# A change to a kernel

A Trainium2 kernel in raw Bass. Each change is traced through the code before it is run; then its result is given, and at the end why.

## The inputs

From the reference program:

~~~python
D_MODEL = 1024
BATCH = 1
SEQ = 256
DEPTH = 1
A_HEADS = 8
A_HEAD_DIM = 64
A_WIDTH = A_HEADS * A_HEAD_DIM
DILATED_PATTERNS = ((128, 1), (512, 4), (2048, 16))
BAND_BLOCK = 128
B_HEADS = 4
QK_NOPE_DIM = 128
QK_ROPE_DIM = 64
QK_HEAD_DIM = QK_NOPE_DIM + QK_ROPE_DIM
V_HEAD_DIM = 128
Q_LORA_RANK = 256
KV_LORA_RANK = 256
B_WIDTH = B_HEADS * V_HEAD_DIM
ROPE_THETA = 10000.0
Q_BLOCK = 128
MIX_WIDTH = A_WIDTH + B_WIDTH
IN_PROJ_WIDTH = 3 * A_WIDTH + Q_LORA_RANK + KV_LORA_RANK + QK_ROPE_DIM
NUM_BUCKETS = 32
MAX_DISTANCE = 2048
N_EXPERTS = 32
TOP_K = 4
D_FF = D_MODEL
SWIGLU_LIMIT = 7.0
SWIGLU_ALPHA = 1.702
EXPERT_BLOCK = 256
RMS_EPS = 1e-6
kernel_name = 'hybrid_dilated_mla_moe_block'
_drawn_inputs = setup_inputs
def setup_inputs(seed: int = 0) -> dict:
    key = jax.random.key(seed)
    ks = jax.random.split(key, 20)
    f32 = jnp.float32
    def nrm(k, shape, scale):
        return jax.random.normal(k, shape, f32) * scale
    def gain(k, shape):
        return 1.0 + 0.02 * jax.random.normal(k, shape, f32)
    L = DEPTH
    return {
        'x': nrm(ks[0], (BATCH, SEQ, D_MODEL), 1.0),
        'attn_norm_g': gain(ks[1], (L, D_MODEL)),
        'w_in': nrm(ks[2], (L, D_MODEL, IN_PROJ_WIDTH), D_MODEL ** -0.5),
        'a_q_norm_g': gain(ks[3], (L, A_HEAD_DIM)),
        'a_k_norm_g': gain(ks[4], (L, A_HEAD_DIM)),
        'rel_bias': nrm(ks[5], (NUM_BUCKETS, A_HEADS), 0.5),
        'q_a_norm_g': gain(ks[6], (L, Q_LORA_RANK)),
        'w_q_b': nrm(ks[7], (L, Q_LORA_RANK, B_HEADS * QK_HEAD_DIM), Q_LORA_RANK ** -0.5),
        'kv_a_norm_g': gain(ks[8], (L, KV_LORA_RANK)),
        'w_kv_b': nrm(ks[9], (L, KV_LORA_RANK, B_HEADS * (QK_NOPE_DIM + V_HEAD_DIM)), KV_LORA_RANK ** -0.5),
        'b_q_norm_g': gain(ks[10], (L, QK_HEAD_DIM)),
        'b_k_norm_g': gain(ks[11], (L, QK_HEAD_DIM)),
        'w_out': nrm(ks[12], (L, MIX_WIDTH, D_MODEL), MIX_WIDTH ** -0.5),
        'ffn_norm_g': gain(ks[13], (L, D_MODEL)),
        'router_w': nrm(ks[14], (L, D_MODEL, N_EXPERTS), D_MODEL ** -0.5),
        'router_b': nrm(ks[15], (L, N_EXPERTS), 0.01),
        'w_gate_up': nrm(ks[16], (L, N_EXPERTS, D_MODEL, 2 * D_FF), D_MODEL ** -0.5),
        'b_gate_up': nrm(ks[17], (L, N_EXPERTS, 2 * D_FF), 0.02),
        'w_down': nrm(ks[18], (L, N_EXPERTS, D_FF, D_MODEL), D_FF ** -0.5),
        'b_down': nrm(ks[19], (L, N_EXPERTS, D_MODEL), 0.02),
    }
def setup_inputs(seed=0):
    import zlib
    import numpy as np
    out = dict(_drawn_inputs(seed))
    spreads = {}
    factors = {'attn_norm_g': 3.108,
     'a_q_norm_g': 2.935,
     'a_k_norm_g': 6.662,
     'q_a_norm_g': 4.427,
     'b_q_norm_g': 3.984,
     'b_k_norm_g': 4.424,
     'b_gate_up': 5.194,
     'b_down': 21.341,
     'kv_a_norm_g': 3.209,
     'ffn_norm_g': 2.863,
     'router_b': 10.185}
    for name, (base, spread) in spreads.items():
        noise = np.random.default_rng([zlib.crc32(name.encode()), seed]).standard_normal(out[name].shape)
        drawn = base * np.exp(spread * noise) if base else spread * noise
        out[name] = jnp.asarray(drawn.astype(out[name].dtype))
    for name, factor in factors.items():
        out[name] = (out[name] * factor).astype(out[name].dtype)
    return out
~~~

## The kernel

This version passes the check below. Parts that the changes do not touch are left out, as marked.

~~~python
from contextlib import ExitStack
import numpy as np
import concourse.bass as bass
from concourse import mybir
F32 = mybir.dt.float32
BF16 = mybir.dt.bfloat16
I32 = mybir.dt.int32
ALU = mybir.AluOpType
ACT = mybir.ActivationFunctionType
AX = mybir.AxisListType.X
P = 128
SEQ, D = 256, 1024
TT = SEQ // P
KD = D // P
HALF = 512
# ... lines 16 to 22 left out
EXPERTS, TOP_K, FF = 32, 4, 1024
LIMIT, ALPHA = 7.0, 1.702
EPS = 1e-6
BUCKETS, MAX_DIST = 32, 2048
NEG = -1e30
LOW = -3e38
SLOT = 64
# ... lines 30 to 33 left out
NCHUNK, DCHUNK = 4, 2
def constants():
    eye = np.eye(P, dtype=np.float32)
    iota = np.tile(np.arange(1, 65, dtype=np.float32), (P, 1))
    before = np.triu(np.ones((P, P), np.float32), 1)
# ... lines 39 to 42 left out
    ang = np.arange(SEQ, dtype=np.float32)[:, None] * inv[None, :]
    cos, sin = np.cos(ang).astype(np.float32), np.sin(ang).astype(np.float32)
    cc = np.concatenate([cos, cos], 1).reshape(TT, P, ROPE).transpose(1, 0, 2).reshape(P, TT * ROPE)
    ss = np.concatenate([-sin, sin], 1).reshape(TT, P, ROPE).transpose(1, 0, 2).reshape(P, TT * ROPE)
    row = np.arange(P, dtype=np.float32)[:, None]
    slot_expert = np.tile(np.arange(EXPERTS, dtype=np.float32), (P, 1))
    eye3 = np.tile(np.eye(EXPERTS, dtype=np.float32), (4, 1))
    c_all = np.concatenate([eye, iota, eye3, causal, cc, ss, np.zeros((P, 128), np.float32), before, ones, row, slot_expert], 1)
    d = 255 - np.arange(384)
    df = np.maximum(d, 1).astype(np.float32)
    half = BUCKETS // 2
    log_b = half + (np.log(df / half) / np.float32(np.log(MAX_DIST / half)) * half).astype(np.int32)
    bucket = np.where(d < half, np.maximum(d, 0), np.minimum(log_b, BUCKETS - 1))
# ... lines 56 to 58 left out
    c_rel = np.concatenate([onehot, np.tile(lnc, (BUCKETS, 1))], 1)
    return np.ascontiguousarray(c_all, np.float32), np.ascontiguousarray(c_rel, np.float32)
C_SMALL = P + 64 + EXPERTS
C_ALL_W = C_SMALL + 2 * P + TT * ROPE * 2 + 128 + 2 * P + 1 + EXPERTS
class Steps:
    def __init__(self, sem, names):
        self.sem, self.names, self.next = sem, list(names), 0
        assert len(set(self.names)) == len(self.names)
    def at(self, name):
        return self.names.index(name) + 1
    def done(self, name, instruction):
# ... lines 70 to 75 stand in the diff
    with ExitStack() as ctx:
        def sb(name, shape, dt=F32):
            return ctx.enter_context(nc.sbuf_tensor(name, shape, dt))
        def sem(name):
            return ctx.enter_context(nc.semaphore(name))
        ring = sb("ring", [P, 2 * KD * 2 * FF])
# ... lines 82 to 87 stand in the diff
        work = sb("work", [P, 4352])
        ident = sb("ident", [P, P])[:, :]
        iota = sb("iota", [P, 64])[:, :]
        eye3 = sb("eye3", [P, EXPERTS])[:, :]
        b_gu = sb("b_gu", [P, HALF])[:, :]
# ... lines 93 to 97 left out
        onehot = sb("onehot", [P, 2, SLOT])
# ... lines 99 to 108 left out
        GT, y_flat, xe_flat, sel_flat, selG_flat, hT, gu_flat = (wcut(n) for n in (256, 1024, 1024, 256, 256, 512, 1024))
        assert w0 == 4352
        y_sb = y_flat.rearrange("p (h n) -> p h n", h=2)
        xeT = xe_flat.rearrange("p (k j) -> p k j", k=KD)
        sel = sel_flat.rearrange("p (t j) -> p t j", t=TT)
        selG = selG_flat.rearrange("p (t j) -> p t j", t=TT)
        g_sb, u_sb = gu_flat[:, 0:512], gu_flat[:, 512:1024]
        sqw = work[:, 0:1280]
        zeros = y_flat[:, 0:HALF]
# ... lines 118 to 121 left out
        hT_last = xe_flat[:, 0:512]
        w_router = hT[:, 0:256].rearrange("p (k e) -> p k e", k=KD)
        k_rot = hT[:, 256:384].rearrange("p (t r) -> p t r", t=TT)
        gq_rope, gk_rope = hT[:, 384:448], hT[:, 448:512]
# ... lines 126 to 128 left out
        before, ones = gu_flat[:, 640:768], gu_flat[:, 768:896]
# ... lines 130 to 132 left out
        def chunks_of(g, chunks=NCHUNK, groups=GROUPS):
# ... lines 134 to 170 left out
        mixT = [late[:, 6144 + t * D:6144 + (t + 1) * D].rearrange("p (k t) -> p k t", k=KD) for t in range(TT)]
        h2T = [flat.rearrange("p (k t) -> p k t", k=KD) for flat in (xe_flat, y_flat)]
# ... lines 173 to 203 left out
        rel_pos = [rcut(TT) for _ in range(2)]
        slot_gate = [rcut(TT) for _ in range(2)]
# ... lines 206 to 213 left out
        tdist = R[0:EXPERTS, 400:400 + MORE]
        tlow = R[0:EXPERTS, 440:440 + MORE]
        table = R[:, 480:480 + 3 * MORE]
        pairs = R[:, 560:561]
# ... lines 218 to 223 stand in the diff
        jobs += [(n, "act", n) for n in ("pC0", "pE0", "pK0")]
        jobs += [(f"xT1{g}", "dve", f"xT1{g}") for g in range(2)] + [(n, "act", n) for n in ("pC1", "pE1", "pK1")]
        jobs += [("gB", "dve", "gB"), ("cT0", "dve", "cT0")]
# ... lines 227 to 238 left out
        place_of = {(t, h): (n, j) for n, (t, hs) in heads_of.items() for j, h in enumerate(hs)}
        jobs += [(n, "dve", f"s{t}h{hs[-1]}") for n, (t, hs) in heads_of.items()]
# ... lines 241 to 247 left out
        ps_gate, ps_up, ps_a, ps_b = (bank[(len(jobs) + n) % 8] for n in range(4, 8))
        jobs += [(n, "dve", n if n[:4] != "rank" else f"posr{n[4]}") for n in tail]
        tail_done = ("oP00", "oP10", "hT00", "oP01", "hT10", "hT01", "oP11a", "lg0", "oP11b", "rank0", "oP11", "hT11", "lg1", "rank1")
        job_at = {n: i for i, (n, _, _) in enumerate(jobs)}
        def bank_of(name):
            return bank[bank_at[job_at[name]]]
        gate_of, up_of, down_of = (ps_gate, ps_a), (ps_up, ps_b), (ps_up, ps_a)
        y_acc = [[bank_of(f"oP{t}{h}") for h in range(2)] for t in range(TT)]
        pe_steps, dve_steps, act_steps, pool_steps = sem("pe_steps"), sem("dve_steps"), sem("act_steps"), sem("pool_steps")
        def first_home(k):
            ps, k0 = (ps_gate, 0) if k < 2 else (ps_a, 2) if k < 6 else (ps_b, 6)
            return ps, (k - k0) * PAIR
        PE = Steps(pe_steps, list(first_done) + [n for n, _, _ in jobs[:-len(tail)] if n not in first_done] + list(tail_done) + ["cnt", "cum", "gateT", "table"])
# ... lines 261 to 289 left out
        POOL = Steps(pool_steps,
                     ["half", "px0", "px1"]
# ... lines 292 to 294 left out
        ld = {n: sem("ld_" + n) for n in ("x0", "x0b", "x1", "g_attn", "gains", "ident", "const", "wCK0", "wCK1", "wCK2", "wCK3", "wCK4", "wCK6", "wQ", "wV", "lora", "rel", "small", "wout0", "wout1",
                                          "bias_a", "b_gu", "b_dn", "gain_pk")}
        st_rev, st_bias = sem("st_rev"), sem("st_bias")
# ... lines 298 to 304 stand in the diff
        xet_first_done, xet_first_ready = sem("xet_first_done"), sem("xet_first_ready")
        gu_first, gu_half = sem("gu_first"), sem("gu_half")
        gt_done, gt_ready = sem("gt_done"), sem("gt_ready")
        gate_ready, up_ready, upgate_ready = sem("gate_ready"), sem("up_ready"), sem("upgate_ready")
# ... lines 309 to 316 stand in the diff
            return t[:, c * (KD // NCHUNK):(c + n) * (KD // NCHUNK), :]
        def gu_dram(e, c, n=1):
# ... lines 319 to 326 stand in the diff
            return DN[b][:, c * (KD // DCHUNK):(c + 1) * (KD // DCHUNK), :]
        SLABS = ((0, 1), (1, 1), (2, 1), (3, 1), (4, 2), (6, 2))
        block = ctx.enter_context(nc.Block())
        @block.sync
        def _(sp):
            w_rows = w_in[0].rearrange("(k p) n -> p k n", p=P)
            w_out_rows = w_out[0].rearrange("(k p) n -> p k n", p=P)
            sp.dma_start(xs[:, 0, 0:HALF], x[0, 0:P, 0:HALF]).then_inc(ld["x0"], 16)
            sp.dma_start(xs[:, 0, HALF:D], x[0, 0:P, HALF:D]).then_inc(ld["x0b"], 16)
            for k, n in SLABS:
                sp.dma_start(w_ce[:, k:k + n], w_rows[:, k:k + n, C_COL:IN_W]).then_inc(ld[f"wCK{k}"], 16)
                sp.dma_start(w_k[:, k:k + n], w_rows[:, k:k + n, 512:1024]).then_inc(ld[f"wCK{k}"], 16)
                if k == 4:
                    sp.dma_start(xs[:, 1, :], x[0, P:SEQ, :]).then_inc(ld["x1"], 16)
            sp.dma_start(iota, c_all[:, P:P + 64]).then_inc(ld["const"], 16)
            sp.dma_start(eye3, c_all[:, P + 64:C_SMALL]).then_inc(ld["const"], 16)
            sp.dma_start(gu_flat[:, 0:C_ALL_W - C_SMALL], c_all[:, C_SMALL:]).then_inc(ld["const"], 16)
# ... lines 344 to 347 left out
            for j in range(4):
                sp.dma_start(b_raw[j * EXPERTS:(j + 1) * EXPERTS, :], b_gate_up[0][:, j * HALF:(j + 1) * HALF]).then_inc(ld["b_gu"], 16)
            sp.dma_start(w_out_sb[0], w_out_rows[:, :, 0:HALF]).then_inc(ld["wout0"], 16)
            sp.dma_start(w_out_sb[1], w_out_rows[:, :, HALF:D]).then_inc(ld["wout1"], 16)
            for g, done in ((3, "pE1"), (0, "pK1"), (1, "pQ1")):
                sp.wait_ge(pe_steps, PE.at(done))
                for c in chunks_of(g):
                    sp.dma_start(fill(GU[0], c), gu_dram(0, c)).then_inc(gu_loaded[0][c], 16)
            for g in range(GROUPS):
                if g == 0:
                    sp.wait_ge(dve_steps, DVE.at("max12"))
                if g == 2:
                    sp.wait_ge(pe_steps, PE.at("pV1"))
                    for c in chunks_of(2):
                        sp.dma_start(fill(GU[0], c), gu_dram(0, c)).then_inc(gu_loaded[0][c], 16)
                    sp.wait_ge(pe_steps, PE.at("vB1"))
                for c in chunks_of(g):
                    sp.dma_start(fill(GU[1], c), gu_dram(1, c)).then_inc(gu_loaded[1][c], 16)
            def first_down(b, c, k0, n):
                sp.dma_start(dn_fill(b, c)[:, k0:k0 + n, :], dn_dram(b, c)[:, k0:k0 + n, :]).then_inc(dn_loaded[b], 16)
# ... lines 368 to 386 left out
            def expert(slot):
                if isinstance(slot, int):
                    return slot
                return sp.value_load(slot_e[0:1, bass.ds(slot, 1)], min_val=0, max_val=EXPERTS - 1)
            def fetch_first():
                e = [expert(b + 2) for b in range(2)]
                for c in range(NCHUNK):
                    sp.wait_ge(gu_first, c + 1)
                    sp.dma_start(fill(GU[0], c)[:, 0:1, :], gu_dram(e[0], c)[:, 0:1, :]).then_inc(gu_half, 16)
                    sp.wait_ge(gu_used, c + 1)
                    sp.dma_start(fill(GU[0], c)[:, 1:2, :], gu_dram(e[0], c)[:, 1:2, :]).then_inc(gu_loaded[0][c - c % 2], 16)
                for c in range(NCHUNK):
                    sp.wait_ge(gu_used, NCHUNK + c + 1)
                    sp.dma_start(fill(GU[1], c), gu_dram(e[1], c)).then_inc(gu_loaded[1][c - c % 2], 16)
                for n in range(2 * DCHUNK):
                    b, c = n // DCHUNK, n % DCHUNK
                    sp.wait_ge(dn_used, n + 1)
                    sp.dma_start(dn_fill(b, c), dn_dram(e[b], c)).then_inc(dn_loaded[b], 16)
            def fetch(i, fine):
                e = [expert(i * 2 + (b + 2)) for b in range(2)]
                m = 1 if fine else 2
                for b in range(2):
                    for c in range(0, NCHUNK, m):
                        sp.wait_ge(gu_used, i * (2 * NCHUNK) + (b * NCHUNK + c + m))
                        sp.dma_start(fill(GU[b], c, m), gu_dram(e[b], c, m)).then_inc(gu_loaded[b][c - c % 2], 16)
                for b in range(2):
                    if fine:
                        for c in range(DCHUNK):
                            sp.wait_ge(dn_used, i * (2 * DCHUNK) + (b * DCHUNK + c + 1))
                            sp.dma_start(dn_fill(b, c), dn_dram(e[b], c)).then_inc(dn_loaded[b], 16)
                    else:
                        sp.wait_ge(dn_used, i * (2 * DCHUNK) + (b + 1) * DCHUNK)
# ... lines 419 to 433 stand in the diff
            sp.wait_ge(dve_steps, DVE.at("main_e"))
            with sp.Fori(1, FINE) as i:
                fetch(i, True)
# ... lines 437 to 448 stand in the diff
                n = job_at[name]
                last_here = [m for m in range(n) if bank_at[m] == bank_at[n]][-1:]
                for m in last_here:
                    _, engine, step = jobs[m]
# ... lines 453 to 460 left out
            keep_busy(HALF)
            keep_busy(3 * P)
            pe.wait_ge(ld["ident"], 16)
            pe.wait_ge(ld["g_attn"], 16)
            b = begin("gA")
            PE.done("gA", nc.tensor.transpose(b[:, 0:8], gr_a, ident[0:8, 0:8]))
            def turn_in(t):
                pe.wait_ge(ld[f"x{t}"], 16)
                for g in range(2):
# ... lines 470 to 472 left out
                    for j in range(4):
                        last = nc.tensor.transpose(b[:, j * P:(j + 1) * P], xs[:, t, (4 * g + j) * P:(4 * g + j + 1) * P], ident)
# ... lines 475 to 480 left out
            def latent(t):
                pe.wait_ge(dve_steps, DVE.at(f"cT{t}"))
                for name, k0, w, n0, n in (("qba", 0, wqb, 0, 384), ("qbb", 0, wqb, 384, 384), ("kva", 2, wkvb, 0, 512), ("kvb", 2, wkvb, 512, 512)):
                    b = begin(f"{name}{t}")
                    for k in range(2):
                        last = nc.tensor.matmul(b[:, 0:n], cT[:, k0 + k, t * P:(t + 1) * P], w[:, k, n0:n0 + n], start=k == 0, stop=k == 1)
                    PE.done(f"{name}{t}", last)
            def slab(t, k0, n, banks):
                pe.wait_ge(ld[f"wCK{k0}"], 32)
                for k in range(k0, k0 + n):
                    if k % 4 == 0:
                        pe.wait_ge(dve_steps, DVE.at(f"xT{t}{k // 4}"))
                    for name, w in ((f"pC{t}", w_ce[:, k, 0:CE_HALF]), (f"pE{t}", w_ce[:, k, CE_HALF:CE_W]), (f"pK{t}", w_k[:, k, :])):
                        last = nc.tensor.matmul(banks[name][:, 0:w.shape[-1]], xT[:, k, t * P:(t + 1) * P], w, start=k == 0, stop=k == KD - 1)
# ... lines 495 to 575 left out
            for g in range(3):
                pe.wait_ge(pool_steps, POOL.at(f"n0{g}"))
# ... lines 578 to 589 left out
            for g in range(6):
                if g < 2:
                    pe.wait_ge(pool_steps, POOL.at(f"n1{g}"))
                else:
                    pe.wait_ge(dve_steps, DVE.at(f"n1{g}"))
                turn(f"P1{g}", [prob[1][:, 2 * g + j // 2, (j % 2) * P:(j % 2 + 1) * P] for j in range(4)])
            def turned(h, kt):
# ... lines 597 to 630 left out
            def logits(t, ks, b):
                for k in ks:
                    if k % 4 == 0:
                        pe.wait_ge(dve_steps, DVE.at(f"hT{t}{k // 4}"))
# ... lines 635 to 662 left out
            def gather_first(blocks, t):
                for k in blocks:
                    ps, at = first_home(k)
                    last = nc.tensor.matmul(ps[:, at:at + PAIR], hn[:, t, k * P:(k + 1) * P], sel[:, t, :], start=False, stop=t == TT - 1,
                                            skip_group_check=True)
# ... lines 668 to 679 left out
            nc.tensor.matmul(ps_gate[:, 2 * PAIR:4 * PAIR], ident, hn[:, 0, 0:SEQ], start=False, stop=True, skip_group_check=True)
# ... lines 681 to 684 left out
            def scatter():
                for t in range(TT):
                    for h in range(2):
                        nc.tensor.matmul(y_acc[t][h][:, :], GT[:, t * P:(t + 1) * P], y_sb[:, h, :],
                                         start=False, stop=False, skip_group_check=True)
            def add_bias(b):
                for u, ps in enumerate((gate_of[b], up_of[b])):
                    for h in range(2):
                        rows = slice((2 * u + h) * EXPERTS, (2 * u + h + 1) * EXPERTS)
                        nc.tensor.matmul(ps[64 * h:64 * h + 64, :], onehot[rows, b, :], b_gu[rows, :], start=False, stop=False,
                                         tile_position=(rows.start, 64 * h))
            def half_columns(w, h):
                return w.rearrange("p (q h c) -> p q h c", h=2, c=4)[:, :, h, :]
            def gate_up_rows(b, rows):
                for k in rows:
                    for u, ps in enumerate((gate_of[b], up_of[b])):
                        for h in range(2):
                            last = nc.tensor.matmul(ps[64 * h:64 * h + 64, :], xeT[:, k, b * SLOT:(b + 1) * SLOT],
                                                    half_columns(GU[b][:, k, u * FF:(u + 1) * FF], h),
                                                    start=k == 0, stop=k == KD - 1)
                return last
            def gate_up_piece(b, c):
                gate_up_rows(b, range(c * KD // NCHUNK, (c + 1) * KD // NCHUNK)).then_inc(gu_used, 1)
            def gate_up(i, b, pieces, fine=False):
                for c in pieces:
                    if c % 2 == 0:
                        pe.wait_ge(gu_loaded[b][c], i * 32 + 16 if fine else (i + 4) * 16)
                    pe.wait_ge(xet_ready, i * 2 + (1 if c < NCHUNK // 2 else 2))
                    gate_up_piece(b, c)
            def gate_up_first(b, pieces):
                for c in pieces:
                    pe.wait_ge(gu_loaded[b][c], 16)
                    pe.wait_ge(xet_ready, 1 if c < NCHUNK // 2 else 2)
                    if b == 0:
                        gate_up_rows(0, range(2 * c, 2 * c + 1)).then_inc(gu_first, 1)
                        gate_up_rows(0, range(2 * c + 1, 2 * c + 2)).then_inc(gu_used, 1)
                    else:
# ... lines 722 to 728 stand in the diff
                pe.wait_ge(h_ready, n + 1)
                for c in range(4):
                    last = nc.tensor.transpose(ps_gate[:, c * P:(c + 1) * P], g_sb[:, c * P:(c + 1) * P], ident)
                last.then_inc(t_done, 1)
            def place_rows(i):
                pe.wait_ge(sel_ready, i * 2 + 1)
                pe.wait_ge(up_ready, i * 2 + 2)
                for t in range(TT):
                    last = nc.tensor.transpose(ps_b[:, t * P:(t + 1) * P], selG[:, t, :], ident)
                last.then_inc(gt_done, 1)
            def down(b):
                for c in range(DCHUNK):
# ... lines 741 to 747 stand in the diff
                pe.wait_ge(hT_ready, i * 2 + 1)
                pe.wait_ge(dn_loaded[0], dn_count)
                down(0)
                turn_hidden(i * 2 + 1)
                pe.wait_ge(gt_ready, i + 1)
                pe.wait_ge(sel_ready, i * 2 + 2)
                gather(range(0, 4)).then_inc(xet_done, 1)
                gather(range(4, KD)).then_inc(xet_done, 1)
                pe.wait_ge(hT_ready, i * 2 + 2)
# ... lines 757 to 759 left out
                down(1)
            def first_pair():
# ... lines 762 to 766 left out
                gate_up_rows(0, range(1, 2)).then_inc(gu_used, 1)
# ... lines 768 to 777 left out
                for t in range(TT):
                    last = nc.tensor.transpose(gate_ps[:, t * P:(t + 1) * P], gate[:, t, :], ident)
# ... lines 780 to 788 left out
                turn_hidden(0)
# ... lines 790 to 792 left out
                place_rows(0)
                down_both(0, 64)
            def pair_of_experts(i, fine):
                gate_up(i, 0, range(0, 2), fine)
                pe.wait_ge(onehot_ready, i * 2 + 1)
                add_bias(0)
                gate_up(i, 0, range(2, 4), fine)
                pe.wait_ge(y_ready, i * 2 + 1)
                gate_up(i, 1, range(0, 2), fine)
                pe.wait_ge(onehot_ready, i * 2 + 2)
                add_bias(1)
                turn_hidden(i * 2)
                gate_up(i, 1, range(2, 4), fine)
                scatter()
                place_rows(i)
                down_both(i, i * 32 + 64 if fine else (i + 7) * 16)
            cnt_ps, cum_ps, table_ps = ps_b[0:EXPERTS, 0:1], ps_b[0:EXPERTS, 8:9], ps_b[:, 64:64 + 3 * MORE]
            gate_ps = ps_a[0:EXPERTS, 0:SEQ]
            pe.wait_ge(act_steps, ACTS.at("b_gu"))
            def last_pair(i):
                gate_up_last(i, 0, range(0, 2))
                pe.wait_ge(onehot_ready, i * 2 + 1)
                add_bias(0)
# ... lines 816 to 846 stand in the diff
            turns_less = pe.value_load(turns[0:1, 0:1], min_val=EXPERTS // 2 - 1, max_val=(EXPERTS + MAX_MORE) // 2 - 1)
            with pe.Fori(1, FINE + 1) as i:
                pair_of_experts(i, True)
# ... lines 850 to 864 stand in the diff
                act.wait_ge(act_steps, ACTS.at(name))
            act.dma_start(ident, c_all[:, 0:P]).then_inc(ld["ident"], 16)
            act.dma_start(gr_a, attn_norm_g[0].rearrange("(k p) -> k p", p=P)).then_inc(ld["g_attn"], 16)
            def square_x(t):
# ... lines 869 to 871 left out
                ACTS.done(f"sqx{t}", nc.scalar.activation(sq[:, 0:D], xs[:, t, :], ACT.Square, scale=float(D) ** -0.5, accum_out=r_x[:, t:t + 1]))
                own(f"sqx{t}")
            square_x(0)
            act.dma_start(rel_tab, c_rel[:, :]).then_inc(ld["rel"], 16)
# ... lines 876 to 889 left out
            def scaled(name, o, n, r):
                act.wait_ge(pe_steps, PE.at(name))
                ACTS.done(name, nc.scalar.activation(o, bank_of(name)[:, 0:n], ACT.Copy, scale=r))
# ... lines 893 to 911 left out
            act.dma_start(bias_a, bass.AP(dram_bias, P - 1, [[A_HEADS * 384 - 1, P], [384, A_HEADS], [1, SEQ]])).then_inc(ld["bias_a"], 16)
# ... lines 913 to 934 left out
            def copied(name, o, i):
# ... lines 936 to 940 left out
            for t in range(TT):
                cols = slice(t * P, (t + 1) * P)
# ... lines 943 to 962 left out
            for u in range(2):
                for h in range(2):
                    for part in range(2):
                        rows = slice((2 * u + h) * EXPERTS, (2 * u + h + 1) * EXPERTS)
# ... lines 967 to 971 left out
            def square(t, g):
                act.wait_ge(dve_steps, DVE.at(f"oP{t}{g}"))
                half = slice(g * HALF, (g + 1) * HALF)
                ACTS.done(f"sq2_{t}{g}", nc.scalar.activation(hn[:, t, half], xs[:, t, half], ACT.Square, scale=float(D) ** -0.5,
                                                              accum_out=ss_2[:, t, g:g + 1]))
            def normalise(t):
                own(f"sq2_{t}1")
                act.wait_ge(pool_steps, POOL.at(f"p2{t}"))
                ACTS.done(f"hn{t}", nc.scalar.activation(hn[:, t, :].rearrange("p (k q) -> p k q", k=KD), xs[:, t, :].rearrange("p (q k) -> p k q", k=KD),
                                                         ACT.Copy, scale=r_2[:, t:t + 1]))
# ... lines 982 to 996 left out
            nc.scalar.activation(GT[0:EXPERTS, :], ps_a[0:EXPERTS, 0:SEQ], ACT.Copy).then_inc(y_ready, 1)
# ... lines 998 to 1000 left out
            def turned_hidden(n, o):
                act.wait_ge(t_done, n + 1)
                nc.scalar.activation(o, ps_gate[:, :], ACT.Copy).then_inc(hT_ready, 1)
            def rows_placed(i):
                act.wait_ge(gt_done, i + 1)
                nc.scalar.activation(GT, ps_b[:, 0:SEQ], ACT.Copy).then_inc(gt_ready, 1)
            def expert_rows(b, n):
                act.wait_ge(dn_used, (n + 1) * DCHUNK)
                for h in range(2):
                    last = nc.scalar.activation(y_sb[64 * b:64 * b + 64, h, :], down_of[b][64 * h:64 * h + 64, :], ACT.Copy)
                last.then_inc(y_ready, 1)
            def pair_of_experts(i):
                sigmoid(0, i * 2)
                turned_hidden(i * 2, hT)
                sigmoid(1, i * 2 + 1)
                rows_placed(i)
                expert_rows(0, i * 2)
                turned_hidden(i * 2 + 1, hT)
# ... lines 1019 to 1037 stand in the diff
            with act.Fori(1, turns_less) as i:
                pair_of_experts(i)
            last_pair(turns_less)
        @block.vector
        def _(dve):
# ... lines 1043 to 1045 left out
            def ps(name, rows=P):
                dve.wait_ge(pe_steps, PE.at(name))
                return bank_of(name)[0:rows, :]
            def mean(name, r, add, times):
                DVE.done(name, V.tensor_scalar(r, r, add, times, ALU.add, ALU.mult))
            def with_gain(name, o, at, n=4):
                src = ps(name)[:, 0:512].rearrange("p (k t) -> p k t", k=4)
# ... lines 1053 to 1055 left out
            DVE.done("gA", V.tensor_copy(gains[:, 0:8], ps("gA")[:, 0:8]))
# ... lines 1057 to 1070 left out
            DVE.done("rel", V.tensor_tensor(rel_rev, ps("rel", A_HEADS)[:, 0:384], rel_tab[0:A_HEADS, 384:768], ALU.add))
# ... lines 1072 to 1074 left out
            DVE.done("gB", V.tensor_copy(gains[:, 8:24], ps("gB")[:, 0:16]))
# ... lines 1076 to 1107 left out
            for t in range(TT):
                cols = slice(t * P, (t + 1) * P)
# ... lines 1110 to 1179 left out
            def place(t):
# ... lines 1181 to 1216 left out
            def first_tokens(k0, n, done):
                ps, o = first_home(k0)
# ... lines 1219 to 1256 left out
            for t in range(TT):
                for b in range(2):
                    last = V.tensor_scalar(selG[:, t, b * SLOT:(b + 1) * SLOT], iota, pos[:, t, b:b + 1], gate[:, t, b:b + 1],
                                           ALU.is_equal, ALU.mult)
            last.then_inc(sel_ready, 1)
            dve.wait_ge(pe_steps, PE.at("table"))
            DVE.done("table", V.tensor_copy(table, ps_b[:, 64:64 + 3 * MORE]))
# ... lines 1264 to 1270 left out
            DVE.done("first_m", V.tensor_scalar(slot_first[:, EXPERTS:SLOTS], table[:, 0:MORE], -8.0 * SLOT, 8.0 * SLOT, ALU.mult, ALU.add))
            own("first_m")
            DVE.done("first", V.scalar_tensor_tensor(slot_first[:, EXPERTS:SLOTS], table[:, MORE:2 * MORE], float(SLOT), slot_first[:, EXPERTS:SLOTS], ALU.mult, ALU.add))
            def select():
                for t in range(TT):
                    for b in range(2):
                        last = V.tensor_scalar(sel[:, t, b * SLOT:(b + 1) * SLOT], iota, rel_pos[b][:, t:t + 1], None, ALU.is_equal)
                last.then_inc(sel_ready, 1)
                for t in range(TT):
                    for b in range(2):
                        last = V.tensor_scalar(selG[:, t, b * SLOT:(b + 1) * SLOT], iota, rel_pos[b][:, t:t + 1], slot_gate[b][:, t:t + 1],
                                               ALU.is_equal, ALU.mult)
                last.then_inc(sel_ready, 1)
            def hidden(b, n):
                dve.wait_ge(gu_used, (n + 1) * NCHUNK)
# ... lines 1286 to 1294 left out
            def pair_of_experts(i):
# ... lines 1296 to 1298 left out
                dve.wait_ge(gt_done, i + 1)
# ... lines 1300 to 1303 left out
            pair_of_experts(0)
            turns_less = dve.value_load(turns[0:1, 0:1], min_val=EXPERTS // 2 - 1, max_val=(EXPERTS + MAX_MORE) // 2 - 1)
            with dve.Fori(1, turns_less) as i:
# ... lines 1307 to 1321 stand in the diff
            def own(name):
                pool.wait_ge(pool_steps, POOL.at(name))
            def rotate(kind, t, o, scratch, cos, sin):
# ... lines 1325 to 1332 left out
            POOL.done("half", G.memset(minus_half[:, :], -0.5))
            own("half")
# ... lines 1335 to 1359 left out
            for b in range(2):
                G.tensor_copy(onehot[:, b, :], eye3[:, b:b + 1].to_broadcast([P, SLOT])).then_inc(onehot_ready, 1)
# ... lines 1362 to 1364 left out
            for g in range(3):
                weighted(f"n0{g}", prob[0][:, 4 * g:4 * g + 4, :], den[:, 0, 4 * g:4 * g + 4], [P, 4, P], "rden0")
            for g in range(2):
                weighted(f"n1{g}", prob[1][:, 2 * g:2 * g + 2, :], den[:, 1, 2 * g:2 * g + 2], [P, 2, SEQ], "rden10")
            pool.wait_ge(pe_steps, PE.at("vB1"))
            POOL.done("zero_G", G.memset(GT, 0.0))
# ... lines 1371 to 1374 left out
            def slot_expert(n):
                if isinstance(n, int):
                    return n
                return pool.value_load(slot_e[0:1, bass.ds(n, 1)], min_val=0, max_val=EXPERTS - 1)
            def select(b, n):
                e = slot_expert(n)
                first = slot_first[:, bass.ds(n, 1)]
                G.tensor_tensor(rel_pos[b].unsqueeze(2), pos[:, :, bass.ds(e, 1)], first.unsqueeze(1).to_broadcast([P, TT, 1]),
                                ALU.subtract).then_inc(select_steps, 1)
                G.tensor_copy(slot_gate[b].unsqueeze(2), gate[:, :, bass.ds(e, 1)]).then_inc(select_steps, 1)
            def pair_of_experts(i):
                for b in range(2):
                    select(b, i * 2 + (b + 2))
                for b in range(2):
                    e = slot_expert(i * 2 + (b + 2))
                    pool.wait_ge(gu_used, i * (2 * NCHUNK) + (b + 1) * NCHUNK)
                    G.tensor_copy(onehot[:, b, :], eye3[:, bass.ds(e, 1)].to_broadcast([P, SLOT])).then_inc(onehot_ready, 1)
# ... lines 1392 to 1394 left out
            with pool.Fori(1, turns_less) as i:
                pool.wait_ge(sel_ready, i * 2 + 1)
                pair_of_experts(i)
_INS = ['x', 'attn_norm_g', 'w_in', 'a_q_norm_g', 'a_k_norm_g', 'rel_bias', 'q_a_norm_g', 'w_q_b', 'kv_a_norm_g', 'w_kv_b',
        'b_q_norm_g', 'b_k_norm_g', 'w_out', 'ffn_norm_g', 'router_w', 'router_b', 'w_gate_up', 'b_gate_up', 'w_down', 'b_down']
def kernel(**inputs):
    import numpy as _np
    import concourse.bacc as _bacc
    from concourse import mybir as _mybir
    from concourse.bass_utils import run_bass_kernel_spmd as _run
# ... lines 1405 to 1417 stand in the diff
    return r.results[0]["out_0_dram"]
~~~

## The check

Each version is built for the chip and then run in the instruction-level simulator with its race detector on. The run must end, and the outputs must be finite and agree with the reference within bounds. A version can fail by a data race, a semaphore race, a deadlock, NaN or inf, wrong values, a read of memory that it has not written, or a refusal by the build. The simulator fills memory that was never written with NaN and refuses most reads of bytes that still belong to an earlier tile.

## Change 1, to the kernel above

~~~diff
--- before.py
+++ after.py
@@ -70,6 +70,8 @@
         assert self.names[self.next] == name, (self.names[self.next], name)
         self.next += 1
         instruction.then_inc(self.sem, 1)
+def by_column_quarters(w):
+    return w.reshape(EXPERTS, P, DCHUNK, KD // DCHUNK, 4, D // 4).transpose(0, 1, 2, 4, 3, 5).reshape(EXPERTS, P, KD * D)
 def layer_kernel(nc, x, attn_norm_g, w_in, a_q_norm_g, a_k_norm_g, rel_bias, q_a_norm_g, w_q_b, kv_a_norm_g,
                  w_kv_b, b_q_norm_g, b_k_norm_g, w_out, ffn_norm_g, router_w, router_b, w_gate_up, b_gate_up,
                  w_down, b_down, c_all, c_rel, out):
@@ -82,6 +84,8 @@
         dring = sb("dring", [P, 2 * KD * D])
         GU = [ring[:, b * KD * 2 * FF:(b + 1) * KD * 2 * FF].rearrange("p (k n) -> p k n", k=KD) for b in range(2)]
         DN = [dring[:, b * KD * D:(b + 1) * KD * D].rearrange("p (k n) -> p k n", k=KD) for b in range(2)]
+        DN_FLAT = [dring[:, b * KD * D:(b + 1) * KD * D] for b in range(2)]
+        down_w = [flat.rearrange("p (c q k n) -> p c q k n", c=DCHUNK, q=4, k=KD // DCHUNK) for flat in DN_FLAT]
         late = dring[:, KD * D:]
         xs = late[:, 4096:6144].rearrange("p (t n) -> p t n", t=TT)
         hn = sb("hn", [P, TT, D])
@@ -218,6 +222,10 @@
         PAIR = 2 * SLOT
         FINE = 3
         y_out = ring[:, 0:2 * D].rearrange("p (t n) -> p t n", t=TT)
+        GT_end = ring[:, 2 * D:2 * D + 4 * P].rearrange("p (b t n) -> p b t n", b=2, t=TT)
+        y_first = ring[:, 2 * D + 512:2 * D + 1024]
+        y_half = ring[:, 2 * D + 1024:2 * D + 1280]
+        y_quarter = [ring[:, 2 * D + 1280 + q * P:2 * D + 1408 + q * P] for q in range(2)]
         bank = [ctx.enter_context(nc.psum_tensor(f"bank{i}", [P, HALF], F32)) for i in range(8)]
         jobs = [("gA", "dve", "gA")]
         jobs += [(f"xT0{g}", "dve", f"xT0{g}") for g in range(2)] + [("rel", "dve", "rel")]
@@ -298,7 +306,8 @@
         st_out = sem("st_out")
         gu_loaded = [[sem(f"gu_loaded{b}{c}") for c in range(NCHUNK)] for b in range(2)]
         dn_loaded = [sem(f"dn_loaded{b}") for b in range(2)]
-        gu_last = [[sem(f"gu_last{b}{c}") for c in range(NCHUNK)] for b in range(2)]
+        GU_LAST = ((0, 0, 2), (0, 2, 2), (1, 0, 2), (1, 2, 1), (1, 3, 1))
+        gu_last = {(b, c): sem(f"gu_last{b}{c}") for b, c, _ in GU_LAST}
         gu_used, dn_used = sem("gu_used"), sem("dn_used")
         select_steps, sel_ready, onehot_ready = sem("select_steps"), sem("sel_ready"), sem("onehot_ready")
         xet_done, xet_ready = sem("xet_done"), sem("xet_ready")
@@ -309,8 +318,9 @@
         sig_ready, h_ready = sem("sig_ready"), sem("h_ready")
         t_done, hT_ready = sem("t_done"), sem("hT_ready")
         y_ready, y_final, out_ready = sem("y_ready"), sem("y_final"), sem("out_ready")
-        dn_last, y_last0, y_last1, out_dve = sem("dn_last"), sem("y_last0"), sem("y_last1"), sem("out_dve")
-        LAST_DOWN = tuple((0, r, 2) for r in range(0, KD, 2)) + ((1, 0, 2), (1, 2, 2)) + tuple((1, r, 1) for r in range(4, KD))
+        dn_last, y_end, out_dve, tile_added = sem("dn_last"), sem("y_end"), sem("out_dve"), sem("tile_added")
+        EIGHTH = KD * D // 8
+        LAST_DOWN = ((0, 0, 4), (0, 4, 4), (1, 0, 2), (1, 4, 2), (1, 2, 1), (1, 6, 1), (1, 3, 1), (1, 7, 0.5), (1, 7.5, 0.5))
         dn_last_loaded = [sem(f"dn_last_loaded{n}") for n in range(len(LAST_DOWN))]
         SEL_OPS = 4
         def fill(t, c, n=1):
@@ -319,8 +329,8 @@
             w = w_gate_up[e] if isinstance(e, int) else w_gate_up[bass.ds(e, 1)].rearrange("a d f -> (a d) f")
             return w.rearrange("(p k) f -> p k f", k=KD)[:, c * (KD // NCHUNK):(c + n) * (KD // NCHUNK), :]
         def dn_whole(e):
-            w = w_down[e] if isinstance(e, int) else w_down[bass.ds(e, 1)].rearrange("a d f -> (a d) f")
-            return w.rearrange("(p k) f -> p k f", p=P)
+            w = w_down[e] if isinstance(e, int) else w_down[bass.ds(e, 1)].rearrange("a p f -> (a p) f")
+            return w.rearrange("p (k n) -> p k n", k=KD)
         def dn_dram(e, c):
             return dn_whole(e)[:, c * (KD // DCHUNK):(c + 1) * (KD // DCHUNK), :]
         def dn_fill(b, c):
@@ -419,15 +429,21 @@
                         sp.dma_start(DN[b], dn_whole(e[b])).then_inc(dn_loaded[b], 16)
             def fetch_last(i):
                 e = [expert(i * 2 + (b + 2)) for b in range(2)]
-                for b in range(2):
-                    for c in range(NCHUNK):
-                        sp.wait_ge(gu_used, i * (2 * NCHUNK) + (b * NCHUNK + c + 1))
-                        sp.dma_start(fill(GU[b], c), gu_dram(e[b], c)).then_inc(gu_last[b][c], 16)
-                for n, (b, r, rows) in enumerate(LAST_DOWN):
-                    c, k = r // 4, r % 4
-                    if k == 0:
-                        sp.wait_ge(dn_used, i * (2 * DCHUNK) + b * DCHUNK + c + 1)
-                    sp.dma_start(dn_fill(b, c)[:, k:k + rows, :], dn_dram(e[b], c)[:, k:k + rows, :]).then_inc(dn_last_loaded[n], 16)
+                def gate_up(b):
+                    for _, c, m in GU_LAST[:2] if b == 0 else GU_LAST[2:]:
+                        sp.wait_ge(gu_used, i * (2 * NCHUNK) + (b * NCHUNK + c + m))
+                        sp.dma_start(fill(GU[b], c, m), gu_dram(e[b], c, m)).then_inc(gu_last[b, c], 16)
+                def down(n):
+                    b, at, size = LAST_DOWN[n]
+                    sp.wait_ge(dn_used, i * (2 * DCHUNK) + (b * DCHUNK + (2 if at >= 4 else 1)))
+                    flat = slice(int(at * EIGHTH), int((at + size) * EIGHTH))
+                    source = w_down[bass.ds(e[b], 1)].rearrange("a p f -> (a p) f")
+                    sp.dma_start(DN_FLAT[b][:, flat], source[:, flat]).then_inc(dn_last_loaded[n], 16)
+                gate_up(0)
+                down(0)
+                gate_up(1)
+                for n in range(1, len(LAST_DOWN)):
+                    down(n)
             fetch_first()
             sp.wait_ge(dve_steps, DVE.at("turns_less"))
             turns_fetch = sp.value_load(turns[0:1, 1:2], min_val=EXPERTS // 2 - 2, max_val=(EXPERTS + MAX_MORE) // 2 - 2)
@@ -437,12 +453,13 @@
             with sp.Fori(FINE, turns_fetch) as i:
                 fetch(i, False)
             fetch_last(turns_fetch)
-            for h in range(2):
-                for t in range(TT):
-                    sp.wait_ge(out_dve if h == 0 else out_ready, t + 1)
-                    half = slice(h * HALF, (h + 1) * HALF)
-                    sp.dma_start(out[0, t * P:(t + 1) * P, half], y_out[:, t, half]).then_inc(st_out, 16)
-            sp.wait_ge(st_out, 16 * 2 * TT)
+            for n, (t, n0, n1) in enumerate(((0, 0, 512), (1, 0, 512), (0, 512, 768))):
+                sp.wait_ge(out_ready, n + 1)
+                sp.dma_start(out[0, t * P:(t + 1) * P, n0:n1], y_out[:, t, n0:n1]).then_inc(st_out, 16)
+            for n, (n0, n1) in enumerate(((512, 768), (768, D))):
+                sp.wait_ge(out_dve, n + 1)
+                sp.dma_start(out[0, P:SEQ, n0:n1], y_out[:, 1, n0:n1]).then_inc(st_out, 16)
+            sp.wait_ge(st_out, 16 * 6)
         @block.tensor
         def _(pe):
             def begin(name):
@@ -722,7 +739,8 @@
                         gate_up_piece(1, c)
             def gate_up_last(i, b, pieces):
                 for c in pieces:
-                    pe.wait_ge(gu_last[b][c], 16)
+                    if (b, c) in gu_last:
+                        pe.wait_ge(gu_last[b, c], 16)
                     pe.wait_ge(xet_ready, i * 2 + (1 if c < NCHUNK // 2 else 2))
                     gate_up_piece(b, c)
             def turn_hidden(n):
@@ -741,7 +759,7 @@
                     for k in range(4):
                         o = k * P + c * SLOT
                         for h in range(2):
-                            last = nc.tensor.matmul(down_of[b][64 * h:64 * h + 64, :], hT[:, o:o + SLOT], DN[b][:, c * 4 + k, h * HALF:(h + 1) * HALF],
+                            last = nc.tensor.matmul(down_of[b][64 * h:64 * h + 64, :], hT[:, o:o + SLOT], down_w[b][:, c, 2 * h:2 * h + 2, k, :],
                                                     start=c == 0 and k == 0, stop=c == DCHUNK - 1 and k == 3)
                     last.then_inc(dn_used, 1)
             def down_both(i, dn_count):
@@ -816,31 +834,87 @@
                 gate_up_last(i, 0, range(2, 4))
                 pe.wait_ge(y_ready, i * 2 + 1)
                 scatter()
+                place_last(i)
+                turn_hidden(i * 2)
+                pe.wait_ge(hT_ready, i * 2 + 1)
+                pe.wait_ge(dn_last_loaded[0], 16)
+                down_first(0)
+                pe.wait_ge(gt_ready, i + 1)
                 gate_up_last(i, 1, range(0, 2))
                 pe.wait_ge(onehot_ready, i * 2 + 2)
                 add_bias(1)
-                turn_hidden(i * 2)
                 gate_up_last(i, 1, range(2, 4))
-                pe.wait_ge(hT_ready, i * 2 + 1)
-                down_last(0, range(0, 6), ps_up, hT)
+                pe.wait_ge(dn_last_loaded[1], 16)
+                down_first(1).then_inc(dn_last, 1)
                 turn_hidden(i * 2 + 1)
-                place_rows(i)
-                down_last(0, range(6, 8), ps_up, hT)
-                pe.wait_ge(gt_ready, i + 1)
+                pe.wait_ge(y_end, 1)
+                for t in range(TT):
+                    for h in range(2):
+                        place = slice(64 * h, 64 * h + 64)
+                        nc.tensor.matmul(y_acc[t][h][:, :], GT_end[place, 0, t, :], y_first[place, :], start=False, stop=False, skip_group_check=True)
                 pe.wait_ge(hT_ready, i * 2 + 2)
-                down_last(1, range(0, 8), ps_b, hT_last)
-            def down_last(b, rows, ps, h_sb):
-                for r in rows:
-                    c, k = r // 4, r % 4
-                    for n, (piece_b, piece_r, _) in enumerate(LAST_DOWN):
-                        if (piece_b, piece_r) == (b, r):
-                            pe.wait_ge(dn_last_loaded[n], 16)
-                    o = k * P + c * SLOT
+                for c in range(DCHUNK):
+                    pe.wait_ge(dn_last_loaded[2 + c], 16)
+                    last = down_half(c)
+                last.then_inc(dn_last, 1)
+                pe.wait_ge(dn_last_loaded[4], 16)
+                down_quarter(ps_b, 2, 0, range(0, 4))
+                pe.wait_ge(y_end, 2)
+                add_rows(0, 0, 256, y_half)
+                pe.wait_ge(dn_last_loaded[5], 16)
+                down_quarter(ps_b, 2, 1, range(0, 4)).then_inc(dn_last, 1)
+                pe.wait_ge(dn_last_loaded[6], 16)
+                down_quarter(ps_a, 3, 0, range(0, 4))
+                pe.wait_ge(y_end, 3)
+                add_rows(1, 0, 128, y_quarter[0])
+                for n in range(2):
+                    pe.wait_ge(dn_last_loaded[7 + n], 16)
+                    last = down_quarter(ps_a, 3, 1, range(2 * n, 2 * n + 2))
+                last.then_inc(dn_last, 1)
+                pe.wait_ge(y_end, 4)
+                pe.wait_ge(out_ready, 3)
+                pe.wait_ge(out_dve, 1)
+                add_rows(1, 256, 128, y_quarter[1])
+            def hidden_rows(h_sb, c, k):
+                return h_sb[:, k * P + c * SLOT:k * P + (c + 1) * SLOT]
+            def down_first(c):
+                for k in range(4):
                     for h in range(2):
-                        last = nc.tensor.matmul(ps[64 * h:64 * h + 64, :], h_sb[:, o:o + SLOT], DN[b][:, r, h * HALF:(h + 1) * HALF],
-                                                start=r == 0, stop=r == KD - 1)
-                if rows[-1] == KD - 1:
-                    last.then_inc(dn_last, 1)
+                        last = nc.tensor.matmul(ps_up[64 * h:64 * h + 64, :], hidden_rows(hT, c, k), down_w[0][:, c, 2 * h:2 * h + 2, k, :],
+                                                start=c == 0 and k == 0, stop=c == 1 and k == 3)
+                return last
+            def down_half(c):
+                for k in range(4):
+                    for g in range(2):
+                        last = nc.tensor.matmul(ps_a[64 * g:64 * g + 64, 0:256], hidden_rows(hT_last, c, k), down_w[1][:, c, g, k, :],
+                                                start=c == 0 and k == 0, stop=c == 1 and k == 3)
+                return last
+            def down_quarter(ps, q, c, rows):
+                for k in rows:
+                    for g in range(2):
+                        last = nc.tensor.matmul(ps[64 * g:64 * g + 64, 0:P], hidden_rows(hT_last, c, k), down_w[1][:, c, q, k, g * P:(g + 1) * P],
+                                                start=c == 0 and k == 0, stop=c == 1 and k == 3)
+                return last
+            def place_last(i):
+                pe.wait_ge(sel_ready, i * 2 + 1)
+                for b in range(2):
+                    for t in range(TT):
+                        for g in range(2):
+                            o = (b * TT + t) * P
+                            last = nc.tensor.matmul(ps_b[64 * g:64 * g + 64, o:o + P], selG[:, t, b * SLOT:(b + 1) * SLOT], ident, start=True, stop=True)
+                last.then_inc(gt_done, 1)
+            def add_rows(h, n0, n, y):
+                for turned in range(2):
+                    for g in range(2):
+                        t = g if turned == 0 else 1 - g
+                        place = slice(64 * g, 64 * g + 64)
+                        last = nc.tensor.matmul(y_acc[t][h][:, n0 + g * n:n0 + (g + 1) * n], GT_end[place, 1, t, :], y[place, :],
+                                                start=False, stop=True, skip_group_check=True)
+                        if turned == 0:
+                            last.then_inc(tile_added, 1)
+                    if turned == 0:
+                        pe.wait_ge(tile_added, 2 * (1 + h + (n0 > 0)))
+                last.then_inc(y_final, 1)
             first_pair()
             pe.wait_ge(gu_half, 16 * NCHUNK)
             pe.wait_ge(dve_steps, DVE.at("turns_less"))
@@ -850,15 +924,6 @@
             with pe.Fori(FINE + 1, turns_less) as i:
                 pair_of_experts(i, False)
             last_pair(turns_less)
-            for h, copied in ((0, y_last0), (1, y_last1)):
-                for q in range(2):
-                    pe.wait_ge(copied, 2 + q)
-                    cols = slice(q * 256, (q + 1) * 256)
-                    for t in range(TT):
-                        last = nc.tensor.matmul(y_acc[t][h][:, cols], GT[:, t * P:(t + 1) * P], y_sb[:, h, cols],
-                                                start=False, stop=True, skip_group_check=True)
-                        if q == 1:
-                            last.then_inc(y_final, 1)
         @block.scalar
         def _(act):
             def own(name):
@@ -1019,19 +1084,19 @@
                 expert_rows(1, i * 2 + 1)
             def last_pair(i):
                 sigmoid(0, i * 2)
+                act.wait_ge(gt_done, i + 1)
+                nc.scalar.activation(GT_end, ps_b[:, :].rearrange("p (b t n) -> p b t n", b=2, t=TT), ACT.Copy).then_inc(gt_ready, 1)
                 turned_hidden(i * 2, hT)
                 sigmoid(1, i * 2 + 1)
+                act.wait_ge(dn_last, 1)
+                nc.scalar.activation(y_first, ps_up[:, :], ACT.Copy).then_inc(y_end, 1)
                 turned_hidden(i * 2 + 1, hT_last)
-                rows_placed(i)
-                act.wait_ge(dn_last, 1)
-                nc.scalar.activation(y_sb[0:64, 0, :], ps_up[0:64, :], ACT.Copy).then_inc(y_last0, 1)
-                act.wait_ge(dn_last, 2)
-                for q in range(2):
-                    cols = slice(q * 256, (q + 1) * 256)
-                    nc.scalar.activation(y_sb[64:128, 0, cols], ps_b[0:64, cols], ACT.Copy).then_inc(y_last0, 1)
-                for t in range(TT):
-                    act.wait_ge(y_final, TT + t + 1)
-                    nc.scalar.activation(y_out[:, t, HALF:D], y_acc[t][1][:, :], ACT.Copy).then_inc(out_ready, 1)
+                for n, (t, n0, n1) in enumerate(((0, 0, 512), (1, 0, 512), (0, 512, 768), (0, 768, 1024))):
+                    act.wait_ge(y_final, max(n, 1))
+                    h = n0 // HALF
+                    nc.scalar.activation(y_out[:, t, n0:n1], y_acc[t][h][:, n0 - h * HALF:n1 - h * HALF], ACT.Copy).then_inc(out_ready, 1)
+                act.wait_ge(out_ready, 4)
+                act.dma_start(out[0, 0:P, 768:D], y_out[:, 0, 768:D]).then_inc(st_out, 16)
             pair_of_experts(0)
             act.wait_ge(dve_steps, DVE.at("turns_less"))
             turns_less = act.value_load(turns[0:1, 0:1], min_val=EXPERTS // 2 - 1, max_val=(EXPERTS + MAX_MORE) // 2 - 1)
@@ -1307,15 +1372,13 @@
                 pair_of_experts(i)
             for b in range(2):
                 hidden(b, turns_less * 2 + b)
-            dve.wait_ge(dn_last, 1)
-            V.tensor_copy(y_sb[0:64, 1, :], ps_up[64:128, :]).then_inc(y_last1, 1)
             dve.wait_ge(dn_last, 2)
-            for q in range(2):
-                cols = slice(q * 256, (q + 1) * 256)
-                V.tensor_copy(y_sb[64:128, 1, cols], ps_b[64:128, cols]).then_inc(y_last1, 1)
-            for t in range(TT):
-                dve.wait_ge(y_final, t + 1)
-                V.tensor_copy(y_out[:, t, 0:HALF], y_acc[t][0][:, :]).then_inc(out_dve, 1)
+            V.tensor_copy(y_half, ps_a[:, 0:256]).then_inc(y_end, 1)
+            for q, ps in enumerate((ps_b, ps_a)):
+                dve.wait_ge(dn_last, 3 + q)
+                V.tensor_copy(y_quarter[q], ps[:, 0:P]).then_inc(y_end, 1)
+                dve.wait_ge(y_final, 2 + q)
+                V.tensor_copy(y_out[:, 1, 512 + q * 256:768 + q * 256], y_acc[1][1][:, q * 256:(q + 1) * 256]).then_inc(out_dve, 1)
         @block.gpsimd
         def _(pool):
             G = nc.gpsimd
@@ -1405,13 +1468,15 @@
     nc = _bacc.Bacc("TRN2", target_bir_lowering=False, num_devices=1, dynamic_dma_scratch_size=1024)
     c_all, c_rel = constants()
     arrays, args = {}, []
-    for name, a in [(n, inputs[n]) for n in _INS] + [("c_all", c_all), ("c_rel", c_rel)]:
+    laid = {n: inputs[n] for n in _INS}
+    laid["w_down"] = by_column_quarters(_np.asarray(inputs["w_down"])[0])
+    for name, a in [*laid.items(), ("c_all", c_all), ("c_rel", c_rel)]:
         a = _np.ascontiguousarray(a)
         arrays[f"in_{name}_dram"] = a
         args.append(nc.dram_tensor(f"in_{name}_dram", a.shape, _mybir.dt.from_np(a.dtype), kind="ExternalInput").ap())
     args.append(nc.dram_tensor("out_0_dram", (1, SEQ, D), _mybir.dt.float32, kind="ExternalOutput").ap())
     for i, name in enumerate(_INS):
-        if name in ("w_gate_up", "w_down"):
+        if name == "w_gate_up":
             args[i] = args[i][0]
     layer_kernel(nc, *args)
     r = _run(nc, [arrays], core_ids=[0])
~~~

### Trace

1. The hunks, in order.
- `by_column_quarters`: host relayout of `w_down` to (e, p, c, q, k, n).
- `DN_FLAT`, `down_w`: new views of `dring`.
- `GT_end`, `y_first`, `y_half`, `y_quarter`: new names in `ring` floats 2048 to 3584.
- `gu_last` now holds 5 semaphores. `y_end` and `tile_added` are new, `y_last0/1` are gone, and `LAST_DOWN` counts in eighths.
- `dn_whole`: reads the new layout.
- `fetch_last`: new pieces and order.
- Output DMAs: 5 on SP, `st_out` 96.
- `gate_up_last`: waits only at piece starts.
- `down`: moving operand `down_w[b][:, c, 2h:2h+2, k, :]`.
- PE `last_pair`: `place_last`, `down_first`, `down_half`, `down_quarter`, `add_rows`; `ps_a`, `ps_b`, `ps_up`, `y_acc`.
- The PE tail loop is removed.
- ACT `last_pair`: new copies, `y_end`, `y_final`, one DMA.
- DVE tail: `y_half`, `y_quarter`, `out_dve`.
- Host: `w_down` is passed laid out.

2. Layout. Row `p*8 + c*4 + k` reshapes to (p, c, k, q, n), and the transpose gives (p, c, q, k, n), as in `down_w`. Chunk c stays floats 4096c to 4096c+4096, so `dn_fill` covers the same bytes. In `down`, q = 2h, 2h+1 are columns 512h to 512h+512. EIGHTH = 1024 is one (c, q). Slot 1 pieces: n=2 is c0 q0-1, n=3 is c1 q0-1, n=4 is c0 q2, n=5 is c1 q2, n=6 is c0 q3, n=7 is floats 7168 to 7680 (k 0-1), n=8 is k 2-3. Each PE wait `dn_last_loaded[n]` matches the piece read next. The `first_down` calls are left out.

3. `fetch_last`, with i = `turns_fetch`. `gu_used >= 8i + 4b + c + m` covers every chunk overwritten, and `dn_used >= 4i + 2b + 1` or `+ 2` covers the chunk. Can `down(0)` ahead of `gate_up(1)` block? It needs `dn_used >= 4i+1`, which the preceding pair's `down(0)` raises from weights fetched earlier. No cycle forms. PE waits on (0,0), (0,2), (1,0), (1,2), (1,3); pieces (0,1), (0,3) and (1,1) arrive in the DMA of the piece before.

4. New names in `ring`. Floats 0 to 3584 are `GU[0]` rows 0 and 1. The write of `GT_end` waits for `gt_done >= i+1`, raised by `place_last`, which follows `gate_up_last(i, 0, ...)`. The Trainium skill, "TensorE: Matmul & The Clock Gate", states that matmuls start and end in program order, so those reads of `GU[0]` are over. `y_first`, `y_half` and `y_quarter` are written later, behind `dn_last`, and each is written whole before its `y_end` increment.

5. `place_last` into `ps_b` (`up_of[1]`). The earlier readers are `hidden(1)` of the previous pair, ordered through `h_ready` in `turn_hidden`, and the copies of gathered tokens, ordered by `xet_ready >= 2i+2`. The removed `place_rows` wait on `up_ready` guarded slot 1 of the same pair, which now comes later. Eight `start=True` matmuls clear bits, not data, and none accumulates. `pe.wait_ge(gt_ready, i + 1)` holds `gate_up_last(i, 1, ...)` until ACT has emptied `ps_b`. `sel_ready >= 2i+1` is the count that the unchanged `place_rows` uses for `selG`.

6. `ps_up`, `ps_gate`, `ps_a`. `down_first(0)` follows `turn_hidden(2i)`, whose `h_ready` wait comes after DVE's reads of `ps_up`. The second `turn_hidden` writes `ps_gate` after `hT_ready >= 2i+1`. `down_half` and the `ps_b` quarter follow `h_ready >= 2i+2`. The `ps_a` quarter overwrites what DVE copies to `y_half`, and `pe.wait_ge(y_end, 2)` stands before it. The bodies of `hidden` and `sigmoid` are partly left out.

7. `y_end` has two incrementing engines. Can DVE's increment meet `y_end >= 1`? DVE waits for `dn_last >= 2`, which `down_half` raises after PE has passed that wait. ACT's increment is therefore first, and values 2, 3 and 4 come from DVE in order.

8. Row tiles. The Trainium skill, "PSUM — Partial Sum Buffer", states that different row tiles must not write one bank at once. The `y_first` adds use row tile h into bank `y_acc[t][h]`, so each bank has one tile. In `add_rows`, turn 0 writes (g0, t0), (g1, t1) and turn 1 writes (g0, t1), (g1, t0). The wait on `tile_added` evaluates to 2, 4 and 6 for the three calls, matching two increments per call. The calls are separated by `y_end` waits and full-height matmuls. The columns are right: h=0 gives 0:256 and 256:512; h=1 gives 0:128, 128:256, then 256:384, 384:512.

9. `y_final`. It becomes 1 after `add_rows(0, 0, 256, y_half)`, 2 after `add_rows(1, 0, 128, ...)` and 3 after `add_rows(1, 256, 128, ...)`. ACT waits with `act.wait_ge(y_final, max(n, 1))`:
- n=0: waits for 1, reads `y_acc[0][0]`, complete at 1.
- n=1: waits for 1, reads `y_acc[1][0]`, complete at 1.
- n=2: waits for 2, reads `y_acc[0][1][:, 0:256]`, complete at 2.
- n=3: waits for 3, reads `y_acc[0][1][:, 256:512]`, complete at 3.
All four counts fit. DVE waits for 2 and 3 for the same columns of `y_acc[1][1]`, a different bank from ACT's.

10. Bank conflicts at the tail. The third `add_rows` writes both `y_acc[t][1]` banks, which ACT (n=2) and DVE (q=0) read. `pe.wait_ge(out_ready, 3)` and `pe.wait_ge(out_dve, 1)` order it after both. The second `add_rows` writes h=1 banks while ACT reads h=0 banks. DVE reads `ps_b` while PE writes `ps_a`. DVE's `ps_a` read follows `dn_last >= 4`, the last write there.

11. Deadlock. ACT order: sigmoid 0, `GT_end`, `hT`, sigmoid 1, `y_first`, `hT_last`, outputs. PE passes `place_last`, then `hT_ready 2i+1`, `gt_ready`, raises `dn_last` 1, and then needs `h_ready 2i+2`, which depends on sigmoid 1, already ahead of `y_first` on ACT. DVE: `y_half`, quarter 0, wait `y_final` 2, `out_dve` 1, quarter 1, wait `y_final` 3. PE raises `y_final` 2 after `y_end` 3 and `dn_last` 4 without further waits on DVE. It then gets `y_end` 4, `out_ready` 3 and `out_dve` 1. The chain completes.

12. Output. SP writes (t0, 0:512), (t1, 0:512), (t0, 512:768), (t1, 512:768), (t1, 768:1024), and ACT writes (t0, 768:1024) behind `act.wait_ge(out_ready, 4)`. Six DMAs give 96, and only the full count is awaited. All of `out` is covered once.

13. Operands. `stop=True` changes nothing on the chip and `skip_group_check=True` is set on the adds. Both operands of each add start at partition 64g, and outputs at 0 or 64 match the form of `gate_up_rows`. The moving operand in `down` has 2 by 256 elements along the partition, 512 columns. `first_pair` and the loops still raise `gt_done` and `gt_ready` once per pair, so `i + 1` holds. `place_last` reads `selG`, and `scatter` reads the old `GT`, which ACT no longer rewrites in the last pair.

14. Weighing. No printed line shows a fault. The riskiest new accesses are the row-tiled writes of `add_rows` into shared banks, closed by `pe.wait_ge(tile_added, ...)`, and the last add against the readers of `y_acc[t][1]`, closed by the `out_ready` 3 and `out_dve` 1 waits. A matmul carrying the `tile_added` increment without an explicit `tile_position` depends on builder behaviour about which the Trainium skill does not say more than that the position must match the start partitions. The forecast is a pass.

Verdict before the run: it passes the check (chance of passing: 77 in 100).

### Result

The version passed the check. It also gave the right result on a Trainium2 chip.

## Why change 1 passed

A near version failed with a data race:

~~~text
PsumBankConflict: PSUM bank conflict (core 0): PE WRITE(bank0) and the earlier PE WRITE(bank0) both use PSUM bank 0, partitions 0-31, and nothing orders them: the earlier instruction is PE instruction #2508 and engine PE is only synchronized with PE instructions through #2498. PSUM collision: two Tensor Engine matmuls from different row tiles (stationary operands at SBUF partitions 64 and 0, tiling mode 64x128) write the same PSUM bank quadrant (partitions 0-127 and 0-127) without ordering. The PE array runs different row tiles of one tiling mode concurrently; on trn2 this is NRT error 1004 (PSUM_COLLISION) at 4 or more fp32 columns per matmul and silently wrong sums at 1-2 columns.
[cut]
~~~

From that version to this one (the hunks that bear on the fault; 4 others are left out):

~~~diff
--- before.py
+++ after.py
@@ -319,5 +319,5 @@
         t_done, hT_ready = sem("t_done"), sem("hT_ready")
         y_ready, y_final, out_ready = sem("y_ready"), sem("y_final"), sem("out_ready")
-        dn_last, y_end, out_dve = sem("dn_last"), sem("y_end"), sem("out_dve")
+        dn_last, y_end, out_dve, tile_added = sem("dn_last"), sem("y_end"), sem("out_dve"), sem("tile_added")
         EIGHTH = KD * D // 8
         LAST_DOWN = ((0, 0, 4), (0, 4, 4), (1, 0, 2), (1, 4, 2), (1, 2, 1), (1, 6, 1), (1, 3, 1), (1, 7, 0.5), (1, 7.5, 0.5))
@@ -902,8 +905,14 @@
                 last.then_inc(gt_done, 1)
             def add_rows(h, n0, n, y):
-                for g, t in ((0, 0), (1, 1), (0, 1), (1, 0)):
-                    place = slice(64 * g, 64 * g + 64)
-                    last = nc.tensor.matmul(y_acc[t][h][:, n0 + g * n:n0 + (g + 1) * n], GT_end[place, 1, t, :], y[place, :],
-                                            start=False, stop=True, skip_group_check=True)
+                for turned in range(2):
+                    for g in range(2):
+                        t = g if turned == 0 else 1 - g
+                        place = slice(64 * g, 64 * g + 64)
+                        last = nc.tensor.matmul(y_acc[t][h][:, n0 + g * n:n0 + (g + 1) * n], GT_end[place, 1, t, :], y[place, :],
+                                                start=False, stop=True, skip_group_check=True)
+                        if turned == 0:
+                            last.then_inc(tile_added, 1)
+                    if turned == 0:
+                        pe.wait_ge(tile_added, 2 * (1 + h + (n0 > 0)))
                 last.then_inc(y_final, 1)
             first_pair()
~~~

The riskiest place is `add_rows`. Its operands `GT_end[place, 1, t, :]` and `y[place, :]` start at partition 0 for g = 0 and 64 for g = 1, which makes two row tiles. Each bank `y_acc[t][h]` receives a write from both, over all 128 partitions, in different columns.

The rule comes from the Trainium skill, "PSUM — Partial Sum Buffer": two TensorE writes from different row tiles of one tiling mode into one bank and quadrant collide, and software must order them. The message states the same rule with the same threshold of 4 fp32 columns; these writes have 256 or 128.

The near version issued `(0, 0), (1, 1), (0, 1), (1, 0)` back to back with no wait. Each bank got a tile-0 and a tile-64 write with only program order between them, and program order lets row tiles overlap. The message names "stationary operands at SBUF partitions 64 and 0" on `bank0`. The pair, #2508 and the later write, is likely within one `add_rows` call; the message does not name the call.

This version splits each call into two turns, each sending the two tiles to different banks. Both first-turn matmuls carry `then_inc(tile_added, 1)`, and `pe.wait_ge(tile_added, 2 * (1 + h + (n0 > 0)))` gives 2, 4 and 6, so the second turn starts after both complete.

The trace in hindsight. Step 8 decided it: it named the row-tile rule and counted the `tile_added` waits 2, 4, 6 correctly.

Step 11's "raises `y_final` 2 after `y_end` 3 and `dn_last` 4" is true only as two separate raises; it is false if read as `dn_last` 4 coming before `y_final` 2. `add_rows(1, 0, 128, y_quarter[0])` raises `y_final` 2 after `dn_last` 3, and `dn_last` reaches 4 afterwards. The chain still completes.

Step 2 rested on the left-out `first_down` calls, step 5 on the left-out `gather` and its copies, step 6 on the bodies of `hidden` and `sigmoid`. Step 5's list of the earlier readers of `ps_b` is incomplete: the previous pair's `rows_placed` copies `ps_b[:, 0:SEQ]` into `GT`, and the `gt_ready` wait in `down_both` orders it. The result settles step 14's doubt: the adds without `tile_position` built, passed the race detector and gave right values on the chip. The trace named no fault.

To carry over. When a change adds matmuls whose operands start at different SBUF partitions (0 and 64), list the PSUM bank and quadrants each one writes. Two row tiles of one tiling mode writing one bank and quadrant need an explicit drain between them, or a wait that passes only after the earlier matmul has completed, such as one on its own increment, even in disjoint columns and in program order.
